# A change to a kernel

A Trainium2 kernel in raw Bass. Each change is traced through the code before it is run; then its result is given, and at the end why.

## The inputs

From the reference program:

~~~python
D_MODEL = 1024
BATCH = 1
SEQ = 256
DEPTH = 2
LRU_WIDTH = D_MODEL // 2
LRU_BLOCKS = 8
LRU_BLOCK = LRU_WIDTH // LRU_BLOCKS
CONV_WIDTH = 4
LRU_C = 8.0
RET_HEADS = 8
RET_DIM = 64
RET_WIDTH = RET_HEADS * RET_DIM
RET_CHUNK = 128
RET_THETA = 10000.0
AB_IN = 2 * LRU_WIDTH + 4 * RET_WIDTH
AB_OUT = LRU_WIDTH + RET_WIDTH
NSA_HEADS = 16
NSA_KV_GROUPS = 4
NSA_HEAD_DIM = 64
NSA_REP = NSA_HEADS // NSA_KV_GROUPS
KV_WIDTH = NSA_KV_GROUPS * NSA_HEAD_DIM
CMP_LEN = 32
CMP_STRIDE = 16
SLC_LEN = 64
SLC_TOPK = 16
WINDOW = 512
NSA_QBLOCK = 32
ROPE_THETA = 500000.0
ROT_DIM = NSA_HEAD_DIM // 4
NSA_IN = NSA_HEADS * NSA_HEAD_DIM + 6 * KV_WIDTH + 3 * NSA_HEADS
FFN_HIDDEN = ((8 * D_MODEL // 3 + 255) // 256) * 256
EPS = 1e-6
NEG = -1e30
BIG = 1e30
N_EVEN = (DEPTH + 1) // 2
N_ODD = DEPTH // 2
GRID_W = 64
CTX_LEN = 256
HEAD_DIM = 64
BRANCH_W = 256
N_BRANCH = 4
A_Q_HEADS = 4
A_KV_HEADS = 2
D_Q_HEADS = 4
D_KV_HEADS = 2
FNET_GROUPS = 4
SGU_GROUPS = 4
GROUP_W = 64
def setup_inputs(seed=0):
    out = dict(first_inputs(seed))
    for name, value in second_inputs(seed + 1).items():
        if name != "x":
            out[name + "_2"] = value
    return out
def setup_inputs(seed=0):
    import zlib
    import numpy as np
    out = dict(_drawn_inputs(seed))
    spreads = {}
    factors = {'attn_norm': 4.966,
     'conv_b': 2.922,
     'gate_a_b': 8.0,
     'gate_x_b': 8.0,
     'cmp_pe_k': 8.0,
     'cmp_pe_v': 32.118,
     'ffn_norm': 5.9,
     'final_norm': 5.69,
     'ctx_2': 4.615,
     'norm_w_2': 8.0,
     'b_ada_2': 3.622,
     'qn_a_2': 8.0,
     'kn_a_2': 8.0,
     'qn_d_2': 8.0,
     'kn_d_2': 8.0,
     'sink_d_2': 8.0,
     'b_sp_2': 8.0,
     'b_merge_2': 8.0}
    for name, (base, spread) in spreads.items():
        noise = np.random.default_rng([zlib.crc32(name.encode()), seed]).standard_normal(out[name].shape)
        drawn = base * np.exp(spread * noise) if base else spread * noise
        out[name] = jnp.asarray(drawn.astype(out[name].dtype))
    for name, factor in factors.items():
        out[name] = (out[name] * factor).astype(out[name].dtype)
    return out
~~~

## The kernel

This version passes the check below. Parts that the changes do not touch are left out, as marked.

~~~python
import numpy as np
import concourse.bass as bass
from concourse import mybir
from contextlib import ExitStack
F32 = mybir.dt.float32
F32R = mybir.dt.float32r
BF16 = mybir.dt.bfloat16
ALU = mybir.AluOpType
ACT = mybir.ActivationFunctionType
AX = mybir.AxisListType
EPS = 1e-6
NSLOT = 3
# ... lines 13 to 18 left out
    def __getattr__(self, name):
        return lambda *a, **k: self
class Signal:
    def __init__(self, sem):
        self.sem, self.n, self.value = sem, 0, {}
    def tick(self, name=None):
        self.n += 1
        if name is not None:
            self.value[name] = self.n
        return self.sem, 1
    def mark(self, name):
        self.value[name] = self.n
    def now(self):
        return self.sem, self.n
    def of(self, name):
        return self.sem, self.value[name]
class Counting(Signal):
    def of(self, name):
        return self.sem, self.value.get(name, 1)
class Banks:
    def __init__(self, psum):
        self.psum, self.place, self.empty = psum, {}, {}
        self.restart()
    def restart(self):
        self.next, self.holds, self.turns = 0, [None] * 8, {}
    def take(self, name, n=1, among=None):
        if among is None:
            at = (self.next + (n == 2 and self.next % 2)) % 8
            self.next = (at + n) % 8
        else:
            turn = self.turns.get(among, 0)
            at, self.turns[among] = among[turn % len(among)], turn + 1
        gone = {}
        for b in range(at, at + n):
            for sem, value in self.empty.get(self.holds[b], {}).items():
                gone[sem] = max(gone.get(sem, 0), value)
            self.holds[b] = name
        self.place[name] = (at, n)
        return self[name], list(gone.items())
    def __getitem__(self, name):
        at, n = self.place.get(name, (0, 2))
        return self.psum[:, at * 512:(at + n) * 512]
    def emptied(self, name, signal):
        self.empty.setdefault(name, {})[signal.sem] = signal.n
class Box:
    pass
def _params_layout():
    cols, at = {}, 0
    for name, n in [("attn_norm", 16), ("ffn_norm", 16), ("final_norm", 8), ("conv_w", 16), ("conv_b", 4),
                    ("ga_b", 4), ("gx_b", 4), ("lam", 4), ("b_ada", 48), ("norm_w2", 16), ("b_merge", 64),
                    ("qkn", 8), ("cvec", 16), ("sink", 8)]:
        cols[name] = (at, n)
        at += n
    return cols, at
def _consts_layout():
    cols, at = {}, 0
    for name, n in [("ident", 128), ("onerow", 64), ("psum1", 1), ("mhalf", 24), ("bones2", 32), ("bones", 128), ("p8", 128),
                    ("rcos", 256), ("rsin", 256), ("ncos", 256), ("nsin", 256), ("ecos", 15),
                    ("esin", 15), ("acos", 256), ("asin", 256), ("masks", 288), ("evis", 2),
                    ("cs", 128), ("ccos", 1), ("csin", 1), ("cneg", 1), ("csign", 1), ("cn", 512), ("sn", 512),
                    ("decay", 2048)]:
        cols[name] = (at, n)
        at += n
    return cols, at
def build(nc, A, out):
    ctx = ExitStack()
    with ctx:
        def sb(name, cols, dt=F32):
            return ctx.enter_context(nc.sbuf_tensor(name, [128, cols], dt))
        def sem(name):
            return ctx.enter_context(nc.semaphore(name))
        PL, PN = _params_layout()
        CL, CN = _consts_layout()
        with nc.sbuf_tensor("branches", [128, 4096], F32R) as zh, nc.sbuf_tensor("branches_low0", [128, 2048], F32R) as zl0:
            zh, zl0 = zh[:, :], zl0[:, :]
        with nc.sbuf_tensor("early", [128, 4128], F32R) as early:
            EX = early[:, :].rearrange("p (s k n) -> p s k n", s=2, k=8)
        ring = sb("ring", NSLOT * SLOT)
        par = sb("par", PN)
        con = sb("con", CN)
# ... lines 99 to 106 stand in the diff
        identM, causalM, beforeM, endM = MK[:, 0:128], MK[:, 128:256], MK[:, 256:384], MK[:, 384:416]
        SM = sb("SM", 640)
        with nc.sbuf_tensor("arena_below", [128, 5632], F32), nc.sbuf_tensor("hidden", [128, 7168], F32R) as hid:
            HH = hid[:, :].rearrange("p (s a n) -> p s a n", s=2, a=14)
        with nc.sbuf_tensor("merged_low", [128, 4096], F32R) as ml, nc.sbuf_tensor("arena_between", [128, 4096], F32):
            with nc.sbuf_tensor("merged", [128, 4096], F32R) as mh, nc.sbuf_tensor("branches_low1", [128, 2048], F32R) as zl1:
                ml, mh, zl1 = ml[:, :], mh[:, :], zl1[:, :]
        arena = sb("arena", ARENA)
        psum = ctx.enter_context(nc.psum_tensor("psum", [128, 4096], F32))
        s_pe, s_ve, s_ac, s_gp = sem("tensor_did"), sem("vector_did"), sem("scalar_did"), sem("gpsimd_did")
        s_stage = [sem(f"stage_landed{j}") for j in range(NSTAGE)]
        s_hi, s_lo = sem("weight_high"), sem("weight_low")
        s_slot = [sem(f"ring_landed{i}") for i in range(NSLOT)]
        s_const = [sem(f"const_landed{i}") for i in range(6)]
        s_x = [sem(f"x_landed{i}") for i in range(4)]
        s_quarter = [sem(f"quarter_landed{i}") for i in range(4)]
        s_pe2 = sem("pe_landed")
        s_out = sem("out_landed")
        s_swap = {name: sem(f"swapped_{name}") for name in SWAPPED}
        def P(name, i=0, n=1):
            a = PL[name][0] + i
            return par[:, a:a + n]
        def C(name, i=0, n=None):
            a, m = CL[name]
            return con[:, a + i:a + (m if n is None else i + n)]
        def view(at, cols, shape=None, **dims):
            v = arena[:, at:at + cols]
            return v.rearrange(shape, **dims) if shape else v
        four, two = dict(shape="p (a n) -> p a n", a=4), dict(shape="p (a n) -> p a n", a=2)
        eight = dict(shape="p (a n) -> p a n", a=8)
        ident = C("ident")
        SQ0, SQ1 = view(0, 2048, **eight), view(2048, 2048, **eight)
        SQC = C("decay").rearrange("p (k n) -> p k n", k=8)
        RT = SM[:, 256:512]
        MODS = [MOD[:, 48 * l:48 * l + 48].rearrange("p (m v) -> p m v", v=2) for l in range(2)]
        first, cut = CL["bones2"][0] + 2, CL["decay"][0]
        NOW, CTX = slice(0, 256), slice(256, 512)
        FLOW = [("ab_in", c) for c in (2, 3, 4, 5, 6, 7, 8, 9, 0, 1, 10, 11)] + [("ab_out", c) for c in range(4)]
        for l in range(2):
            FLOW += [(f"{n}_{l}", c) for c in range(11) for n in ("w1", "w3")] + [(f"w2_{l}", c) for c in range(11)]
            if l == 0:
                FLOW += [("nsa_in", 4), ("nsa_in", 5), ("nsa_gates", 0)] + [("nsa_in", c) for c in (6, 8, 7, 9, 0, 1, 2, 3)]
                FLOW += [("nsa_out", c) for c in range(4)]
        for l in range(2):
            FLOW += [(f"in_{l}", c) for c in ((1, 4, 0, 3, 2, 5), (0, 3, 2, 5, 1, 4))[l] + (8, 9, 10, 6, 7)]
            FLOW += [(f"merge_{l}", c) for c in range(20)]
            FLOW += [(f"out_{l}", c) for c in range(4)]
        def half(m):
            (name, c), lo = FLOW[m // 2], m % 2 * 1024
            j, i = m % NSTAGE, m // 2 % 2
            return (A[name][c][:, lo:lo + 1024], stage[:, j * 1024:j * 1024 + 1024], WH[i][:, lo:lo + 1024],
                    WL[i][:, lo:lo + 1024], j)
        class Stream:
            def __init__(self):
                self.n = 0
            def ahead(self):
                ms = range(2 * self.n + 2 * (self.n > 0), min(2 * self.n + 4, 2 * len(FLOW)))
                self.n += 1
                return ms
        def quarter(j):
            src, raw, hi, lo, _ = half(j // 2)
            return [v[:, j % 2 * 512:j % 2 * 512 + 512] for v in (src, raw, hi, lo)]
        def load(e, m):
            src, raw, _, _, j = half(m)
            if m >= NSTAGE:
                if m < NSTAGE + 2:
                    e.wait_ge(*ve.of(f"hn.low{2 * m - 2 * NSTAGE + 1}"))
                else:
                    e.wait_ge(s_lo, m - NSTAGE - 1)
            e.dma_start(raw, src).then_inc(s_stage[j], 16)
        def high(e, m):
            _, raw, hi, _, j = half(m)
            e.wait_ge(s_stage[j], 16 * (m // NSTAGE + (j >= 2)))
            if m >= 4 and m % 2 == 0:
                e.wait_ge(*pe.of(f"chunk{m // 2 - 2}"))
            e.activation(hi, raw, ACT.Copy).then_inc(s_hi, 1)
        def low(e, m):
            _, raw, hi, lo, _ = half(m)
            e.wait_ge(s_hi, m - 1)
            e.tensor_tensor(lo, raw, hi.bitcast(F32), ALU.subtract).then_inc(s_lo, 1)
# ... lines 187 to 195 left out
        class Chunk:
            def __init__(self, flow, name, c, blocks=8):
# ... lines 198 to 200 left out
                self.hi, self.lo = [v[self.n % 2].rearrange("p (k c) -> p k c", k=blocks) for v in (WH, WL)]
# ... lines 202 to 1071 left out
        def attend_tensor(e, p, units, S, T, scores, values, beside, steps, last=None, behind=iter(())):
# ... lines 1073 to 1161 left out
        def attend_scalar(e, p, units, S, T, beside, steps, share, done=lambda n: None):
# ... lines 1163 to 1259 left out
        N.S = [view(11250 + 1024 * n, 1024) for n in range(3)]
        N.w2 = view(14340, 128, "p (a c) -> p a c", a=2)
        N.T = [N.Tc] + [view(4096 + 1024 * n, 1024) for n in range(2)]
        N.units, N.at = [], []
# ... lines 1264 to 1271 left out
        for it in range(2):
            for t2 in range(2):
                for f in range(2):
                    for br in range(3):
                        gt = N.gt[:, it, :].rearrange("p (g h b) -> p g h b", g=4, h=4)[:, 2 * t2:2 * t2 + 2,
                                                                                      2 * f:2 * f + 2, br]
                        if br == 0:
                            N.units.append(Unit(2, 16, 128, mask=endM[:, it * 16:it * 16 + 16], gate=gt,
                                                seen=C("evis", it, 1)))
                        else:
                            N.units.append(Unit(2, 128 * (it + 1), 256, mask=causalM, at=128 * it, gate=gt))
                        N.at.append((it, t2, f, br))
# ... lines 1284 to 1741 left out
        class Layer:
            def __init__(self, l):
# ... lines 1744 to 1772 left out
                for br in range(2):
                    for it in range(self.nt):
                        for h in range(2):
                            k0 = 0 if it < 2 else 256
                            rate = self.rs[br][:, 8 + 4 * it + 2 * h:10 + 4 * it + 2 * h].rearrange("p (q h) -> p q h", q=2)
                            self.units.append(Unit(1, 512 - k0, 512, rate,
                                                   (causalM, beforeM)[it] if br == 1 and it < 2 else None, 128 * (1 - it),
                                                   (sink[:, :, h:h + 1], nsink[:, :, h:h + 1]) if br else None))
                            self.at.append((br, it, h, k0))
# ... lines 1782 to 2573 left out
        for signal, before in zip((pe, ve, ac, gp), counted):
# ... lines 2575 to 2646 left out
    before = np.where(i[None, :] >= i[:, None], 0.0, NEG)
# ... lines 2648 to 2670 left out
    I = {k: np.asarray(v) for k, v in inputs.items()}
# ... lines 2672 to 2776 left out
~~~

## The check

Each version is built for the chip and then run in the instruction-level simulator with its race detector on. The run must end, and the outputs must be finite and agree with the reference within bounds. A version can fail by a data race, a semaphore race, a deadlock, NaN or inf, wrong values, a read of memory that it has not written, or a refusal by the build. The simulator fills memory that was never written with NaN and refuses most reads of bytes that still belong to an earlier tile.

## Change 1, to the kernel above

~~~diff
--- before.py
+++ after.py
@@ -99,8 +99,8 @@
         X = sb("X", 4096)[:, :].rearrange("p (k n) -> p k n", k=8)
         XX = sb("XX", 8192, F32R)[:, :].rearrange("p (s k n) -> p s k n", s=2, k=8)
         XH, XL = XX[:, 0], XX[:, 1]
-        WH = [sb(f"WH{i}", 2048, F32R)[:, :] for i in range(2)]
-        WL = [sb(f"WL{i}", 2048, F32R)[:, :] for i in range(2)]
+        split = sb("split", 4 * 2048 + 128, F32R)
+        WH, WL = [[split[:, at:at + 2048] for at in ats] for ats in ((16, 2048 + 64), (2 * 2048 + 32, 3 * 2048 + 96))]
         stage = sb("stage", NSTAGE * 1024)
         MOD = sb("MOD", 100)
         MK = sb("masks", 416, BF16)
~~~

### Trace

1. The diff has one hunk. It removes four tensors, `WH0`, `WH1`, `WL0`, `WL1`, each [128, 2048] F32R, and adds one tensor `split` of 4 * 2048 + 128 = 8320 F32R columns. `WH` and `WL` become lists of two column slices of it. No semaphore, wait, PSUM bank or instruction is altered. `stage`, `MOD` and `masks` follow it in allocation order.

2. Ranges of the views. `ats` for `WH` is (16, 2048 + 64 = 2112), so `WH[0]` is columns 16..2063 and `WH[1]` is 2112..4159. `ats` for `WL` is (4096 + 32 = 4128, 6144 + 96 = 6240), so `WL[0]` is 4128..6175 and `WL[1]` is 6240..8287.

3. Do any two ranges meet? `WH[0]` ends at 2064 (exclusive) and `WH[1]` starts at 2112: a gap of 48. `WH[1]` ends at 2112 + 2048 = 4160 (exclusive), while `WL[0]` starts at 4128. Columns 4128..4159 belong to both: 32 columns, 128 bytes per partition. `WL[0]` ends at 6176 and `WL[1]` starts at 6240: a gap of 64. `WL[1]` ends at 8288, inside 8320. Exactly one pair overlaps: the last 32 columns of `WH[1]` and the first 32 of `WL[0]`.

4. Who writes those columns? In `half(m)`, `i = m // 2 % 2` and `lo = m % 2 * 1024`. The tail of `WH[1]` is local columns 2016..2047, in the half with `i` = 1 and `m` odd: m = 3, 7, 11. `high` writes it on the scalar engine by `e.activation(hi, raw, ACT.Copy).then_inc(s_hi, 1)`. The head of `WL[0]` is local columns 0..31, in the half with `i` = 0 and `m` even: m = 0, 4, 8. `low` writes it on the vector engine by `e.tensor_tensor(lo, raw, hi.bitcast(F32), ALU.subtract).then_inc(s_lo, 1)`.

5. Order for the steady stream. Chunk n holds halves 2n and 2n+1. `high(7)` belongs to chunk 3 and writes the `WH[1]` tail; `low(8)` belongs to chunk 4 and writes the `WL[0]` head. `high(8)` waits for `pe.of("chunk2")`, which frees `i` = 0 from chunk 2, and not for chunk 3. `low(8)` waits `s_hi >= 7`. The count against m reflects the early quarter path, whose lines are partly unseen. No printed wait makes `low(8)` follow the matmuls of chunk 3.

6. Is there a closing order on the reader's side? Double buffering by `n % 2` means that chunk 4's split is written while TensorE reads chunk 3 through `self.hi` and `self.lo`. TensorE reading `WH[1]` columns 2016..2047 for chunk 3 while VectorE writes `low(8)` over them is therefore unordered by `high`'s wait on chunk 2. Some left-out line could add a wait around `low`, but the printed `low` has only `s_hi`.

7. Opposite direction. `high(7)` of chunk 3 is gated (through m = 6) by `chunk1`, while chunk 2 may still be read from `WL[0]`. The activation of m = 7 rewrites the first 32 columns of `WL[0]` with high parts of chunk 3, with nothing ordering it after chunk 2's matmuls. A write by ScalarE against a read by TensorE is again unordered.

8. Even in a schedule with luck, would the values be right? Chunk 4's low parts landing before chunk 3's matmuls finish would replace the high part of 32 weight columns, so wrong values follow on some schedules. The race is between different engines on the same SBUF bytes, and the detector works on that ordering, so it is met first.

9. First chunks. `FLOW[0]` and `FLOW[1]` go through `quarter(j)`, whose callers are left out. The same slices serve them: chunk 0's low in `WL[0]` and chunk 1's high in `WH[1]` share the 32 columns, so the conflict is already present before chunk 2.

10. Space and legality. The new tensor is 8320 * 4 = 33280 bytes against 32768 before: 512 bytes more per partition. The full total cannot be formed from the printed lines. Starts at 16, 2112, 4128 and 6240 columns are multiples of 4 bytes, the alignment that the Trainium skill asks of an fp32 operand. The slices stay 2048 wide, so `rearrange("p (k c) -> p k c", k=blocks)` holds, and the dtype stays F32R.

11. Weighing: columns 4128..4159 are shared by two live buffers of neighbouring chunks, and the printed waits protect only same-parity reuse. An unordered cross-engine access comes first; corrupted weights are its later consequence. The forecast is a data race.

Verdict before the run: it fails with a data race (chance of passing: 3 in 100).

### Result

The version failed with a data race.

~~~text
RaceCondition: Single-core race (core 0)
WRITE(split) without proper synchronization with prior op READ(split) which is PE instruction #10, but this WRITE is only synchronized with PE instructions through #0.
Prior Instruction I-64 :  PE Matmult out=[dt.float32@psum_set:[[4096, 128], [1, 256]]] in=[dt.float32r@XX_set+256:[[8192, 128], [1, 256]], dt.float32r@split_set+4128:[[8320, 128], [1, 128]]] start_tensor_calc=False stop_tensor_calc=False tile_size=(128, 128) tile_position=(0, 0) 
Current Instruction I-12595 : ACT Activation wait:S[stage_landed3]>=16 out=[dt.float32r@split_set+3136:[[8320, 128], [1, 1024]]] in=[dt.float32@stage_set+3072:[[4096, 128], [1, 1024]], 0, 1, 0] func=ActivationFunctionType.Copy  update:S[weight_high]++1
~~~

## Trying a fix

Steps 3 and 9 found this: the ACT write covers `split` 3136..4159, the second half of `WH[1]`, from `stage_landed3`; the PE read covers 4128..4255, the start of `WL[0]`. They share 4128..4159. Exchanging the offsets 64 and 32 separates them and keeps the single tensor.

~~~diff
--- before.py
+++ after.py
@@ -101,5 +101,5 @@
         XH, XL = XX[:, 0], XX[:, 1]
         split = sb("split", 4 * 2048 + 128, F32R)
-        WH, WL = [[split[:, at:at + 2048] for at in ats] for ats in ((16, 2048 + 64), (2 * 2048 + 32, 3 * 2048 + 96))]
+        WH, WL = [[split[:, at:at + 2048] for at in ats] for ats in ((16, 2048 + 32), (2 * 2048 + 64, 3 * 2048 + 96))]
         stage = sb("stage", NSTAGE * 1024)
         MOD = sb("MOD", 100)
~~~

The ranges become 16..2063, 2080..4127, 4160..6207 and 6240..8287, all disjoint and inside 8320 columns. The waits that served four separate tensors then protect the same four buffers again. The tensor size is unchanged from the version that already built and ran, so space is no new risk. What remains is a left-out line that depends on the old tensors being separate, which is unlikely. Chance of passing: 95 in 100.

The patched version passed the check.

The run confirms that the overlap was the fault: with 64 and 32 exchanged, the race is gone and no second fault shows in the simulator; the patched version was not run on a chip. The patch cures it, since no two buffers share a byte. No wait is added and the single tensor `split` stays; only the starts of `WH[1]` and `WL[0]` move, by 32 columns each. No other printed place needs mending.

## Why change 1 failed

Buffers that are live together must share no byte unless a wait or an explicit drain orders their uses. In `high`, only `if m >= 4 and m % 2 == 0` gives a wait on `pe.of(...)`, so the first fill of `WH[1]` has none. Separate allocation was the protection before the change.

A chip would be harmed: the Trainium skill's architecture page calls unsynchronized concurrent access to the same memory by independent engines a real hazard. A late chunk 0 matmul could read high parts of chunk 1 as its low weights. Such wrong values were not run.

The trace in hindsight. Step 3 decided it, and the patched version bears it out.

Step 7 has the reported direction, a ScalarE write against a TensorE read of `WL[0]`, but on chunks 3 and 2; the checker met it one round earlier, on chunks 1 and 0, where the printed `high` gives m = 3 no wait on TensorE.

Step 9 is false in "`FLOW[0]` and `FLOW[1]` go through `quarter(j)`": the message shows m = 3, a half of `FLOW[1]`, written whole at 1024 columns with `stage_landed3>=16`, which is `high`. Its conclusion, a conflict already before chunk 2, is confirmed.

Step 4 is inexact in giving m = 0 to `low`: `load` waits for `hn.low1` and `hn.low3` at m = 4 and 5, and for `s_lo` to reach 1 at m = 6, so the counts of `low` begin at m = 2 and the first two halves likely take the quarter path. Step 5's pair, `low(8)` against chunk 3, is not named by the message. Step 6 left unseen waits open; for m = 3 the message settles that none sufficed.

To carry over. When separate buffers become slices of one tensor, compute start plus width for every slice and compare it with the next start. For any shared columns, check that a wait orders each write against the other buffer's reads and writes, in the steady stream and at the first fills, which here carry no wait on the reader.
